# A change to a kernel

A Trainium2 kernel in raw Bass. Each change is traced through the code before it is run; then its result is given, and at the end why.

## The inputs

From the reference program:

~~~python
D_MODEL = 1024
BATCH = 1
SEQ = 2048
DEPTH = 1
MLA_HEADS = 8
MLA_Q_RANK = 256
MLA_KV_RANK = 128
MLA_NOPE_DIM = 64
MLA_ROPE_DIM = 32
MLA_QK_DIM = MLA_NOPE_DIM + MLA_ROPE_DIM
MLA_V_DIM = 64
MLA_WIDTH = MLA_HEADS * MLA_V_DIM
DSA_HEADS = 8
DSA_KV_HEADS = 2
DSA_HEAD_DIM = 64
DSA_WIDTH = DSA_HEADS * DSA_HEAD_DIM
DSA_ROT_DIM = DSA_HEAD_DIM // 4
IDX_HEADS = 8
IDX_DIM = 32
IDX_ROT_DIM = IDX_DIM // 4
INDEX_TOPK_MAX = 256
ROPE_THETA = 500000.0
Q_BLOCK = 128
NORM_EPS = 1e-6
IN_SPLITS = (
    MLA_Q_RANK, MLA_KV_RANK, MLA_ROPE_DIM, MLA_WIDTH,
    DSA_HEADS * DSA_HEAD_DIM, DSA_KV_HEADS * DSA_HEAD_DIM,
    DSA_KV_HEADS * DSA_HEAD_DIM, DSA_WIDTH,
    IDX_HEADS * IDX_DIM, IDX_DIM, IDX_HEADS,
    D_MODEL, D_MODEL,
)
D_IN = sum(IN_SPLITS)
N_MIXERS = 4
EPS = 1e-6
NEG = -1e30
BIG = 1e30
T5_BUCKETS = 32
T5_MAX_DIST = 128
ATTN_HEADS = 16
HEAD_DIM = D_MODEL // ATTN_HEADS
KV_HEADS = 4
GQA = ATTN_HEADS // KV_HEADS
SWA_WINDOW = 128
RWKV_HEAD = 64
def setup_inputs(seed=0):
    out = dict(first_inputs(seed))
    for name, value in second_inputs(seed + 1).items():
        if name != "x":
            out[name + "_2"] = value
    return out
def setup_inputs(seed=0):
    import zlib
    import numpy as np
    out = dict(_drawn_inputs(seed))
    spreads = {}
    factors = {'norm_gain': 8.0,
     'b_merge': 8.0,
     'mla_q_norm': 8.0,
     'mla_kv_norm': 8.0,
     'mla_q_gain': 8.0,
     'mla_k_gain': 8.0,
     'dsa_q_gain': 8.0,
     'dsa_k_gain': 8.0,
     'norm_g_2': 5.798,
     'a_sinks_2': 64.0}
    for name, (base, spread) in spreads.items():
        noise = np.random.default_rng([zlib.crc32(name.encode()), seed]).standard_normal(out[name].shape)
        drawn = base * np.exp(spread * noise) if base else spread * noise
        out[name] = __import__('jax').numpy.asarray(drawn.astype(out[name].dtype))
    for name, factor in factors.items():
        out[name] = (out[name] * factor).astype(out[name].dtype)
    return out
~~~

## The kernel

This version passes the check below. Parts that the changes do not touch are left out, as marked.

~~~python
import math
from contextlib import ExitStack
import numpy as np
import concourse.bass as bass
from concourse import mybir
from concourse.alu_op_type import AluOpType as ALU
F32 = mybir.dt.float32
F32R = mybir.dt.float32r
BF16 = mybir.dt.bfloat16
I32 = mybir.dt.int32
ACT = mybir.ActivationFunctionType
AX = mybir.AxisListType
P = 128
T = 2048
NT = T // P
D = 1024
KD = D // P
GT = 512
NG = T // GT
EPS = 1e-6
H = 8
QK, NOPE, ROPE_M = 96, 64, 32
HD = 64
KV = 2
# ... lines 25 to 32 left out
WH, WKV, WG = 16, 4, 4
# ... lines 34 to 48 left out
class Space:
    def __init__(self, nc, *ranges):
        self.nc, self.ranges = nc, [list(r) for r in ranges]
    def __call__(self, name, shape, dtype=F32):
        size = -(-math.prod(shape[1:]) * (2 if dtype == BF16 else 4) // 32) * 32
        for r in self.ranges:
            if r[1] - r[0] >= size:
                r[0] += size
                return self.nc.alloc_sbuf_tensor_at(name, shape, dtype, offset=r[0] - size)
        raise ValueError(f"no room for {name}")
# ... lines 59 to 91 left out
def stage_front(nc, sem, ident, a, h_dram, qkT, qbT, kbT, qiT, kiT, va, vb, wi, bias, mla):
# ... lines 93 to 95 left out
    place = lambda t, b: 6 * t + BLOCKS.index(b)
    S = 4
    stores_of = lambda z: 96 if BLOCKS[z % 6] == 5 else 32
    stored_until = lambda z: sum(stores_of(y) for y in range(z % S, z, S))
    with ExitStack() as c:
        sb = lambda n, s, d=F32: c.enter_context(nc.sbuf_tensor(f"b_{n}", s, d))
        wh = [sb(f"wh{x}", [P, KD, w], F32R) for x, (_, w) in enumerate(PARTS)]
        wl = [sb(f"wl{x}", [P, KD, w], F32R) for x, (_, w) in enumerate(PARTS)]
        uqs = [sb(f"uq_{n}", [P, 2, H * QK], F32R) for n in ("hi", "lo")]
        ukvs = [sb(f"ukv_{n}", [P, D], F32R) for n in ("hi", "lo")]
        xt = sb("xt", [P, 2, D])
# ... lines 107 to 129 left out
        ss, ms, sd, rs = (sb(n, [P, NT]) for n in ("ss", "ms", "sd", "rs"))
# ... lines 131 to 144 left out
        const_in, gain_in, pos_in, freq_made, w_hi, w_lo, trig_r, trig, ident_made = (
# ... lines 146 to 148 left out
        w_in = sem("b_w_in", n_raw)
        x_in, h_stored = sem("b_x_in", 2), sem("b_h_stored", 2)
# ... lines 151 to 399 left out
        def _(dve):
# ... lines 401 to 503 left out
            def split_up():
                for n in range(n_w, n_raw):
                    k = n - n_w
                    dve.wait_ge(w_hi, 3 * KD + k + 1)
                    hi, lo, src = ((uqs[0][:, k], uqs[1][:, k], raw[n % slots][:, 0:H * QK]) if k < 2 else
# ... lines 509 to 717 left out
class Attention:
# ... lines 719 to 731 left out
    def pool_start(self, pool): ...
    def wait_bias(self, dve, n, s): ...
    def place_probs(self, space, r):
# ... lines 735 to 740 stand in the diff
    r, c = 0, 0
    for n, u in enumerate(units):
        at.append([])
        covers.append([])
        for s, keys in enumerate(u["keys"]):
# ... lines 746 to 754 left out
    return max(place for place, (j, s0) in enumerate(unit["blocks"]) if s0 <= s)
# ... lines 756 to 759 left out
    half = -(-keys // (2 * P)) * P
# ... lines 761 to 765 left out
        for place, (j, s0) in enumerate(u["blocks"]):
# ... lines 767 to 769 left out
    pieces, at, begin = [], 0, -trail
# ... lines 771 to 807 left out
def stage_attention(nc, sem, tag, ident, layer, space):
    units = layer.units
    R, S = layer.small, layer.split_ring
# ... lines 811 to 817 left out
    n_b = [sum(len(u["blocks"]) for u in units[:n]) for n in range(len(units) + 1)]
# ... lines 819 to 822 left out
    with ExitStack() as c:
        sb = lambda n, s, d=F32: space(f"{tag}_{n}", s, d)
# ... lines 825 to 837 left out
        p_o = c.enter_context(nc.psum_tensor(f"{tag}_p_o", [P, 2, GT], F32))
        scored, moved, shifted, exped, turned, hi_done, lo_done, multiplied, inverted, inv_turned, spread_done, weighed, out_done = (
# ... lines 840 to 850 stand in the diff
            return rooms[r][:, c0 + k0:c0 + k0 + w]
        @block.sync
        def _(sp):
            ahead = layer.ahead
            for n in range(ahead):
                layer.load(sp, n)
            for n in range(len(units)):
                if n + ahead < len(units):
                    layer.load(sp, n + ahead)
                if n >= 1:
                    sp.wait_ge(out_done, n)
# ... lines 862 to 872 stand in the diff
            i = 0
            behind = []
            def multiply():
                n, place, j, s0 = behind.pop(0)
                b = n_b[n] + place
                if place == 0:
                    layer.wait_values(pe, n)
# ... lines 880 to 884 left out
                hi, lo = th[:, b % S, s0 * P:GT], tl[:, b % S, s0 * P:GT]
# ... lines 886 to 937 left out
        def _(dve):
            layer.dve_start(dve)
            i = 0
            for step in steps:
# ... lines 942 to 960 left out
                elif step[0] == "B":
# ... lines 962 to 969 left out
                    if place == 0:
# ... lines 971 to 976 left out
                        nc.vector.reciprocal(inv[:, n % 2], sums[:, n % R, 0]).then_inc(inverted, 1)
                elif step[0] == "O":
                    n = step[1]
                    dve.wait_ge(multiplied, n_b[n + 1])
                    dve.wait_ge(spread_done, n + 1)
                    if not layer.packed:
                        if n >= 2:
                            dve.wait_ge(stored[n % 2], 16 * (n // 2))
                        nc.vector.tensor_tensor(ot[:, n % 2], p_o[0:HD, n % 2], spread[0:HD, n % 2],
                                                ALU.mult).then_inc(out_done, 1)
                        continue
                    if n >= 2:
# ... lines 989 to 994 stand in the diff
            for step in steps:
                if step[0] == "E":
                    _, n, s, e = step
                    k0, w = exp_pieces(units[n], s, layer.exp_width)[e]
                    act.wait_ge(shifted, n_sub(n, s) + 1)
                    if n >= R and s == 0:
                        act.wait_ge(inverted, n - R + 1)
                    nc.scalar.activation(probs(n, s, k0, w), probs(n, s, k0, w), ACT.Exp, bias=shift[:, n % R, s:s + 1],
                                         scale=layer.scale, accum_out=sums[:, n % R, e, s:s + 1]).then_inc(exped, 1)
                elif step[0] == "B":
                    _, n, place, j, s0 = step
                    b = n_b[n] + place
                    act.wait_ge(turned, b + 1)
                    if b >= S:
                        act.wait_ge(multiplied, b - S + 1)
                    nc.scalar.activation(th[:, b % S, s0 * P:GT], p_t[:, ring(n, place), s0 * P:GT],
                                         ACT.Copy).then_inc(hi_done, 1)
                elif step[0] == "V":
                    n = step[1]
                    act.wait_ge(inv_turned, n + 1)
                    if n >= 2:
# ... lines 1016 to 1021 stand in the diff
            n_shifted = n_totaled = 0
            for step in steps:
                if step[0] == "S" and step[6]:
# ... lines 1025 to 1027 left out
                    pool.wait_ge(moved, piece[n, s, ch] + 1)
                    if n >= R:
                        pool.wait_ge(exped, n_exp[n - R, s])
                    if ch:
                        nc.gpsimd.tensor_scalar(shift[:, n % R, s:s + 1], m, maxes[:, n % R, s, ch - 1:ch],
                                                -layer.scale, ALU.max, ALU.mult).then_inc(shifted, 1)
                    else:
                        nc.gpsimd.tensor_scalar(shift[:, n % R, s:s + 1], m, -layer.scale, None,
                                                ALU.mult).then_inc(shifted, 1)
                elif step[0] == "B" and step[2] == 0 and halved(step[1]):
                    n = step[1]
                    n_totaled += 1
# ... lines 1040 to 1045 stand in the diff
                    if n_totaled:
                        pool.wait_ge(totaled, n_totaled)
                    pool.wait_ge(weighed, n + 1)
                    if n >= 1:
                        pool.wait_ge(out_done, n)
                    nc.gpsimd.tensor_copy(lower[:], halves[HD:P, n % 2]).then_inc(lowered, 1)
                    pool.wait_ge(lowered, n + 1)
                    if n >= 2:
                        pool.wait_ge(stored[n % 2], 16 * (n // 2))
                    nc.gpsimd.tensor_tensor(ot[:, n % 2], halves[0:HD, n % 2], lower[:],
                                            ALU.add).then_inc(out_done, 1)
class Mla(Attention):
    scale = QK ** -0.5
    tag = "mla"
    def __init__(self, nc, qkT, va, oT, bias_job, at, lo_odd):
        self.nc, self.qkT, self.va, self.oT, self.bias_job, self.at = nc, qkT, va, oT, bias_job, at
        self.of = [(h, NG - 1 - g if h % 2 else g) for h in range(H) for g in range(NG)]
        self.units = [dict(keys=[P * (NG * g + s + 1) for s in range(4)],
                           blocks=[(j, max(0, j - 4 * g)) for j in range(4 * g + 4)])
                      for _, g in self.of]
        pairs = {("hi", 0): at, ("hi", 1): at + 7 * H_HALF // 4, ("lo", 0): at + H_HALF, ("lo", 1): lo_odd}
        self.q, self.k = ([[nc.alloc_sbuf_tensor_at(f"mla_{x}_{half}{p}", [QK, T], F32R,
                                                    offset=pairs[half, p] + H_HALF // 8 * z) for p in range(2)]
# ... lines 1069 to 1074 stand in the diff
    def setup(self, nc, sem, space, sems):
        sb = lambda n, s, d=F32: space(f"mla_{n}", s, d)
        self.sems = sems
# ... lines 1078 to 1098 left out
            sp.wait_ge(self.sems["multiplied"], self.sems["n_b"][n])
            self.index_in.load_h(sp, 0)
    def sync_end(self, sp):
        self.bias_job.finish(sp)
# ... lines 1103 to 1116 left out
            sp.wait_ge(self.sems["multiplied"], self.sems["n_b"][NG * (h - 1)])
        for half in range(2):
# ... lines 1119 to 1152 left out
H_HALF = NT * KD * P * 4
# ... lines 1154 to 1157 left out
def index_steps(tiles, chunks):
# ... lines 1159 to 1166 left out
    steps, given = [("W", 0), ("W", 1)], 0
# ... lines 1168 to 1183 left out
        before, after = tiles[n - 1] if n else None, tiles[n - 2] if n >= 2 else None
# ... lines 1185 to 1196 left out
        for place, _, step in sorted(marks):
# ... lines 1198 to 1210 left out
class IndexInputs:
    def __init__(self, nc, space, at, qiT, kiT, wi, h_dram, w_in, b_merge):
        self.nc, self.qiT, self.kiT, self.wi, self.h_dram, self.w_in, self.b_merge = (
            nc, qiT, kiT, wi, h_dram, w_in, b_merge)
        self.hT = [nc.alloc_sbuf_tensor_at(f"i_hT_{n}", [P, NT, KD, P], F32R, offset=at + H_HALF * x)
                   for x, n in enumerate(("hi", "lo"))]
        sb = lambda n, s, d=F32: space(f"i_{n}", s, d)
# ... lines 1218 to 1226 left out
        self.g_stored = [nc.alloc_semaphore(name=f"i_g_stored{x}") for x in range(2)]
        self.m_stored = nc.alloc_semaphore(name="i_m_stored")
# ... lines 1229 to 1235 left out
        for half in range(2):
# ... lines 1237 to 1257 left out
def stage_index(nc, sem, ident, given, space, mask, gates, after):
    with ExitStack() as c:
        sb = lambda n, s, d=F32: space(f"i_{n}", s, d)
# ... lines 1261 to 1291 left out
        w_hi, w_split, filled, evacuated = (sem(f"i_{n}") for n in ("w_hi", "w_split", "filled", "evacuated"))
        stored, g_stored, q_later = given.m_stored, given.g_stored, sem("i_q_later", 2)
        consts, scored, relued, summed, masked, started, signed, stepped, counted, turned, made, fixed = (
# ... lines 1295 to 1301 left out
        place = {t: x for x, t in enumerate(tiles)}
# ... lines 1303 to 1546 left out
class Dsa(Attention):
    scale = HD ** -0.5
    tag = "dsa"
    rooms = (4 * T, 5 * T)
    def __init__(self, nc, qbT, kbT, vb, mask, oT, early, late):
        self.nc, self.qbT, self.kbT, self.vb, self.mask, self.oT = nc, qbT, kbT, vb, mask, oT
        self.k_hi = early("dsa_k_hi", [P, KV, T], F32R)
        self.q = early("dsa_q", [P, 2, H, P], F32R)
        self.m = early("dsa_mask", [P, 2, T], BF16)
        self.k_lo = late("dsa_k_lo", [P, KV, T], F32R)
# ... lines 1557 to 1562 stand in the diff
        self.sems = sems
    pieces = (slice(0, GT), slice(GT, T))
    def load_early(self, sp):
# ... lines 1566 to 1569 left out
    def load_late(self, sp):
        for x, at in enumerate(self.pieces):
            self.load_keys(sp, x, self.k_lo, 1)
            sp.dma_start(self.v[:, at.start // P:at.stop // P].bitcast(F32),
                         self.vb[at].rearrange("(j p) (g e) -> p j g e", p=P, g=KV)).then_inc(self.kv_in[x], 16)
    def load_keys(self, sp, x, dst, half):
        at = self.pieces[x]
# ... lines 1577 to 1585 left out
        sp.wait_ge(self.sems["moved"], self.sems["n_s"][KV * (t - 1)])
        self.load_queries(sp, t)
    def load_queries(self, sp, t):
        at, keys = slice(t * P, (t + 1) * P), P * (t + 1)
        for half in range(2):
# ... lines 1591 to 1593 left out
        sp.dma_start(self.m[:, t % 2, 0:keys], self.mask[at, 0:keys]).then_inc(self.m_in[t % 2], 16)
    def wait_scores(self, pe, n):
        t = n // KV
        pe.wait_ge(self.q_in[t % 2], 32 * (t // 2 + 1))
        if n in (0, 4 * KV):
            pe.wait_ge(self.kv_in[n // (4 * KV)], 16 * 5)
    def wait_values(self, pe, n): ...
# ... lines 1601 to 1609 stand in the diff
        t, g = n // KV, n % KV
        q = self.q[:, t % 2, 4 * g + s]
        self.nc.tensor.matmul(out, q, self.k_hi[:, g, k0:k0 + w], start=True, stop=False)
        return self.nc.tensor.matmul(out, q, self.k_lo[:, g, k0:k0 + w], start=False, stop=True)
    def bias(self, n, s, k0, w):
        return self.m[:, n // KV % 2, k0:k0 + w]
    def values(self, n, j):
        return self.v[:, j, n % KV]
    def store(self, n):
        t, g = n // KV, n % KV
# ... lines 1620 to 1637 left out
        sb = lambda n, s: ctx.enter_context(self.nc.sbuf_tensor(f"t_{n}", s, F32))
        self.hot, self.tab = sb("hot", [32, 3 * P]), sb("tab", [32, WH])
        self.ps = ps
        self.loaded, self.product, self.filled = (sem(f"t_{n}") for n in ("loaded", "product", "filled"))
# ... lines 1642 to 1657 left out
        self.stored = sem("t_stored")
# ... lines 1659 to 1666 left out
CHUNKS = 3
# ... lines 1668 to 1701 left out
        for half in range(2):
# ... lines 1703 to 1707 left out
def stage_banded(nc, sem, ident, x1, rs, band, spread, hT, oT, at, final):
# ... lines 1709 to 1715 left out
    with ExitStack() as c:
        space = Space(nc, (at + 6 * BAND_W + 8192, nc.sbuf_usable_end))
        sb = lambda n, s, d=F32: space(f"win_{n}", s, d)
        wh, wl, xt, gain, sink, x_in, const_in = (band.wh, band.wl, band.xt, band.gain, band.sink, band.x_in,
# ... lines 1720 to 1741 left out
        p_o = c.enter_context(nc.psum_tensor("win_p_o", [P, GT], F32))
        w_in_done = sem("win_w_in", KD // 2)
        x_stored, stored = (sem(f"win_{n}", 2) for n in ("x_stored", "stored"))
# ... lines 1745 to 1756 stand in the diff
        raw_of = lambda k: raw[k // 2][:, k % 2 * GT:(k % 2 + 1) * GT]
        tile_of = lambda u: u // WKV
        slots_of = lambda t: ([3] if t >= 3 else []) + [0] if t % 3 == 0 else [t % 3]
        first_key = lambda u: P if tile_of(u) == 0 else 0
        def free(eng, use):
            eng.wait_ge(released[ring[use] % 3], ring[use] // 3 + 1)
        def is_turned(eng, use):
            eng.wait_ge(turned, ring[use] + 1)
        @block.sync
        def _(sp):
# ... lines 1767 to 1800 left out
            for p in range(2):
                sp.wait_ge(stored[p], 16 * UNITS // 2)
        @block.gpsimd
        def _(pool):
# ... lines 1805 to 1807 left out
            def store_x(t):
                for half in range(2):
                    free(pool, ("X", t, half))
# ... lines 1811 to 1820 stand in the diff
                if u >= 3:
                    pool.wait_ge(exped, 4 * (u - 3) + 4)
                nc.gpsimd.tensor_tensor(sink_arg[:, u % 3], sink[:, h:h + 4], shift[:, u % 3], ALU.add)\
                    .then_inc(sink_shifted, 1)
            def add_sinks(u):
                pool.wait_ge(exped, 4 * u + 4)
                if u >= 3:
                    pool.wait_ge(inverted, u - 2)
                nc.gpsimd.tensor_tensor(total[:, u % 3], sums[:, u % 3], e_sink[:, u % 3], ALU.add)\
                    .then_inc(summed, 1)
            def normalise(u):
                pool.wait_ge(inverted, u + 1)
# ... lines 1833 to 1840 stand in the diff
                i, g = divmod(m, WKV)
                if 0 <= m - 4 < UNITS:
                    sink_argument(m - 4)
                if 0 <= m - 5 < UNITS:
                    add_sinks(m - 5)
                    normalise(m - 5)
# ... lines 1847 to 1853 stand in the diff
        def _(pe):
            def turn(use):
                kind, t, j = use
                r = ring[use]
                if kind == "X":
                    pe.wait_ge(x_normed, t + 1)
                    blocks = [xt[:, t % 2, (4 * j + x) * P:(4 * j + x + 1) * P] for x in range(4)]
# ... lines 1861 to 2034 left out
        def _(dve):
            def evacuate(t, ch):
                use = CHUNKS * t + ch
                p = p_p[:, use % 2]
                if ch == 0:
                    dve.wait_ge(v_hi, t + 1)
                    src, hi, lo = p[:, 4 * HD:], v[:, t % 4, :, 0:HD], v[:, t % 4, :, HD:P]
                else:
                    dve.wait_ge(q_hi, 2 * t + ch)
                    src, hi, lo = p, qs[:, ch - 1, :, 0:HD], qs[:, ch - 1, :, HD:P]
# ... lines 2045 to 2132 left out
BAND_W = 16384
class BandInputs:
    def __init__(self, nc, ctx, at, x1, gain, sinks, w_qkv):
        self.x1, self.gain_dram, self.sinks, self.w_qkv = x1, gain, sinks, w_qkv
        self.gain = ctx.enter_context(nc.sbuf_tensor("win_gain", [P, KD], F32))
        self.sink = ctx.enter_context(nc.sbuf_tensor("win_sink", [P, WH], F32))
        self.wh, self.wl = ([nc.alloc_sbuf_tensor_at(f"win_w{half}{ch}", [P, KD, GT], F32R,
                                                     offset=at + BAND_W * (2 * ch + x)) for ch in range(CHUNKS)]
                            for x, half in enumerate("hl"))
# ... lines 2142 to 2152 stand in the diff
        self.o, self.gate = (nc.alloc_sbuf_tensor_at(f"m_{n}", [P, 2, 4, 2 * P], F32, offset=at + 8192 * x)
                             for x, n in enumerate(("o", "gate")))
        self.x = nc.alloc_sbuf_tensor_at("m_x", [P, 2, D], F32, offset=at + 16384)
        self.junk = nc.alloc_sbuf_tensor_at("m_junk", [P, D], F32, offset=at + 24576)
        self.merged = nc.alloc_sbuf_tensor_at("m_merged", [P, KD, 2 * P], F32, offset=at - 8192)
# ... lines 2158 to 2163 stand in the diff
        at = slice(g * 2 * P, (g + 1) * 2 * P)
        sp.dma_start(self.o[:, y], self.sources[y].rearrange("(k p) t -> p k t", p=P)[:, :, at])\
# ... lines 2166 to 2171 stand in the diff
        return self.early[n] if n < len(self.early) else self.raw[(n - len(self.early)) % len(self.raw)]
    def load_first(self, sp):
        self.load_branch(sp, 0)
# ... lines 2175 to 2177 left out
            self.load_branch(sp, n)
def stage_merge(nc, sem, given, gates, w_out, residual, out, rs, at, band):
    GO = 2 * P
# ... lines 2181 to 2195 stand in the diff
        merged = given.merged
        ah = sb("ah", [P, KD, GO], F32R)
        al = sb("al", [P, KD, GO], F32R)
        ss, ms, sd = (sb(n, [P, NT]) for n in ("ss", "ms", "sd"))
        p_b = c.enter_context(nc.psum_tensor("m_p_b", [P, 4, 2, GO], F32))
# ... lines 2201 to 2211 stand in the diff
        early = len(given.early)
        band_raw = [y.rearrange("p k t -> p (k t)") for y in (o[:, 0], o[:, 1], gate[:, 0], gate[:, 1])]
        band_part = lambda n: band_raw[n // 2 % 4][:, n % 2 * GT:(n % 2 + 1) * GT]
        def halves_of(n):
            if n < KD:
                return tuple(y[:, n].rearrange("p x k f -> p (x k f)") for y in (bh, bl))
            return wh[:, n - KD], wl[:, n - KD]
        @block.sync
        def _(sp):
            def load_w(n):
                sp.wait_ge(w_lo, n - early + 1 if n < early + len(raw) else n - len(raw) + 1)
                if n < KD:
                    given.load_branch(sp, n)
# ... lines 2225 to 2230 stand in the diff
            def load_m(n):
                g, q = divmod(n, 4)
                if n >= 2:
                    sp.wait_ge(summed, 2 * n - 2)
                for y in range(2):
                    r = 1024 * (y + 1) + 2 * q * P
                    sp.dma_start(m[:, n % 2, y], gates[r:r + 2 * P].rearrange("(f p) t -> p f t", p=P)[:, :, tok(g)])\
                        .then_inc(m_in[n % 2], 16)
            def load_x(t):
                if t >= 2:
                    sp.wait_ge(stored[t % 2], 16 * (t // 2))
                    sp.wait_ge(squared, t - 1)
# ... lines 2243 to 2277 left out
                    load_x(t + 2)
            sp.wait_ge(summed, KD * n_groups)
            band.load_x(sp, 0)
# ... lines 2281 to 2288 stand in the diff
                for f in range(KD):
                    if g == 0:
                        pe.wait_ge(w_lo, f + 1)
                    if KD * g + f >= 4:
                        pe.wait_ge(weighed, KD * g + f - 3)
                    for y in range(2):
                        if f == 0:
                            pe.wait_ge(o_lo, 2 * g + y + 1)
                        for k in range(KO):
                            last = mm3(nc.tensor, p_b[:, f % 4, y], (bh[:, f, y, k], bl[:, f, y, k]),
                                       (oh[:, y, k], ol[:, y, k]), start=k == 0, stop=k == KO - 1)
# ... lines 2300 to 2321 left out
        def _(act):
            def round_weights(n):
                act.wait_ge(w_in[n], 16)
                nc.scalar.activation(halves_of(n)[0], given.place(n), ACT.Copy).then_inc(w_hi, 1)
            def round_o(g):
                for y in range(2):
                    act.wait_ge(gated, 2 * g + y + 1)
                    if g >= 1:
                        act.wait_ge(branched, KD * g)
                    nc.scalar.activation(oh[:, y], o[:, y], ACT.Copy).then_inc(o_hi, 1)
# ... lines 2332 to 2338 left out
            def square(t):
# ... lines 2340 to 2342 left out
                else:
                    act.wait_ge(w_lo, 2 * KD)
                nc.scalar.activation(junk[:], x[:, t % 2], ACT.Square, accum_out=ss[:, t:t + 1]).then_inc(squared, 1)
                act.wait_ge(meaned, t + 1)
                nc.scalar.activation(sd[:, t:t + 1], ms[:, t:t + 1], ACT.Sqrt).then_inc(rooted, 1)
            def round_band(ch):
                if ch == 0:
                    act.wait_ge(band.const_in, 32)
                    act.wait_ge(branched, KD * n_groups)
                for k in range(KD):
                    n = KD * ch + k
# ... lines 2354 to 2361 stand in the diff
            round_a(0)
            for n in range(KD, 2 * KD):
                round_weights(n)
            for g in range(1, n_groups + 1):
                if g + 1 < n_groups:
                    round_o(g + 1)
                if g == n_groups - 1:
                    round_band(0)
                square(2 * g - 2)
                if g < n_groups:
                    round_a(g)
                if g == n_groups - 1:
                    round_band(1)
# ... lines 2375 to 2384 stand in the diff
                dve.wait_ge(w_hi, n + 1)
                hi, lo = halves_of(n)
                nc.vector.tensor_tensor(lo, given.place(n), hi.bitcast(F32), ALU.subtract).then_inc(w_lo, 1)
            def gate_group(g):
                for y in range(2):
                    dve.wait_ge(o_in[y], 32 * (g + 1))
                    nc.vector.tensor_tensor(o[:, y], o[:, y], gate[:, y], ALU.mult).then_inc(gated, 1)
            def weigh(g, f):
                n, c = KD * g + f, 4 * g + f // 2
                dve.wait_ge(branched, n + 1)
                dve.wait_ge(m_in[c % 2], 32 * (c // 2 + 1))
# ... lines 2396 to 2403 left out
            def split_a(g):
                for q in range(4):
                    dve.wait_ge(a_hi, 4 * g + q + 1)
                    y = slice(2 * q, 2 * q + 2)
                    nc.vector.tensor_tensor(al[:, y], merged[:, y], ah[:, y].bitcast(F32),
                                            ALU.subtract).then_inc(a_lo, 1)
            def add(t):
                dve.wait_ge(x_in[t % 2], 16 * (t // 2 + 1))
                dve.wait_ge(filled, t + 1)
                nc.vector.tensor_tensor(x[:, t % 2], p_y[:, t % 2].rearrange("p a b -> p (a b)"), x[:, t % 2],
                                        ALU.add).then_inc(added, 1)
            def mean(t):
                dve.wait_ge(squared, t + 1)
                nc.vector.tensor_scalar(ms[:, t:t + 1], ss[:, t:t + 1], 1.0 / D, EPS, ALU.mult,
# ... lines 2418 to 2424 stand in the diff
                    dve.wait_ge(band_hi, n + 1)
# ... lines 2426 to 2433 stand in the diff
                weigh(0, n - early)
                split_weights(n)
            for f in range(KD - early, KD):
                if f == KD // 2:
                    gate_group(1)
                weigh(0, f)
            split_a(0)
            for n in range(KD, 2 * KD):
                split_weights(n)
# ... lines 2443 to 2461 left out
def stage_final(nc, sem, given, x1, w_out, final_gain, out, at):
    GO = 2 * P
    n_groups = T // GO
    BANKS = KD // 2
    with ExitStack() as c:
        space = Space(nc, (at + 6 * BAND_W + 16384, nc.sbuf_usable_end))
        sb = lambda n, s, d=F32: space(f"f_{n}", s, d)
        zh, zl, hs, a, x, h_in, a_in = given.zh, given.zl, given.hs, given.a, given.x, given.h_in, given.a_in
        oh = sb("oh", [P, KD, D], F32R)
        ol = sb("ol", [P, KD, D], F32R)
# ... lines 2472 to 2476 left out
        ss, ms, sd, fs = (sb(n, [P, NT]) for n in ("ss", "ms", "sd", "fs"))
        p_z = c.enter_context(nc.psum_tensor("f_p_z", [P, BANKS, 2, GO], F32))
        p_y = c.enter_context(nc.psum_tensor("f_p_y", [P, 2, 2, GT], F32))
        w_in = sem("f_w_in", KD)
        r_in, stored = (sem(f"f_{n}", 2) for n in ("r_in", "stored"))
# ... lines 2482 to 2636 left out
def program(nc, a, out):
    with ExitStack() as c:
        sem = Sems(nc)
# ... lines 2640 to 2651 left out
        rs = c.enter_context(nc.sbuf_tensor("rs_2", [P, NT], F32))
        with ExitStack() as c1:
# ... lines 2654 to 2656 left out
            index_in = IndexInputs(nc, rest, at, qiT, kiT, wi, h_dram, a["w_in"][0],
                                   a["b_merge"][0].rearrange("a n -> (a n)"))
            kept = rest.ranges[0][0]
            mla = Mla(nc, qkT, va, oaT, bias, at, kept)
# ... lines 2661 to 2663 left out
            stage_attention(nc, sem, "mla", ident, mla, Space(nc, (kept + H_HALF // 4, end)))
            sem.end_stage()
        piece = H_HALF // 4
        dsa = Dsa(nc, qbT, kbT, vb, mask, obT, Space(nc, (at, at + piece), (at + H_HALF, at + H_HALF + piece)),
                  Space(nc, (at + piece, at + 2 * piece), (at + H_HALF + piece, at + H_HALF + 2 * piece)))
        stage_index(nc, sem, ident, index_in, Space(nc, (kept, end)), mask, gates, dsa)
        sem.end_stage()
        dsa_space = Space(nc, (at + 2 * piece, at + H_HALF), (at + H_HALF + 2 * piece, end))
        w_in, qkv = a["a_w_in_2"][0], (WH + 2 * WKV) * HD
        band_space = c.enter_context(ExitStack())
        band = BandInputs(nc, band_space, -(-(nc.sbuf_base + 128) // 64) * 64, x1, a["norm_g_2_p"], a["a_sinks_2"][0],
                          a["w_qkv_p"])
# ... lines 2676 to 2682 stand in the diff
        sem.end_stage()
        stage_banded(nc, sem, ident, x1, rs, band, spread, h2T, o2T, at, final)
        sem.end_stage()
        stage_final(nc, sem, final, x1, a["a_w_out_2"][0], a["final_g_2"], out[0], at)
        sem.end_stage()
def front_layouts(given):
    by_part = lambda x, n: np.ascontiguousarray(x.reshape(n, P).T)
    w = given["w_in"][0]
    packed = np.zeros((3, KD, P, GT), w.dtype)
    for part, (columns, _) in enumerate(PARTS):
        for c0, n, at in columns:
# ... lines 2694 to 2704 left out
_INS = ["x", "positions", "norm_gain", "w_in", "b_merge", "mla_q_norm", "mla_w_uq", "mla_kv_norm",
# ... lines 2706 to 2708 left out
def kernel(**inputs):
# ... lines 2710 to 2712 left out
    given = {name: np.ascontiguousarray(inputs[name]) for name in _INS}
# ... lines 2714 to 2724 left out
~~~

## The check

Each version is built for the chip and then run in the instruction-level simulator with its race detector on. The run must end, and the outputs must be finite and agree with the reference within bounds. A version can fail by a data race, a semaphore race, a deadlock, NaN or inf, wrong values, a read of memory that it has not written, or a refusal by the build. The simulator fills memory that was never written with NaN and refuses most reads of bytes that still belong to an earlier tile.

## Change 1, to the kernel above

~~~diff
--- before.py
+++ after.py
@@ -735,6 +735,9 @@
         return space(f"{self.tag}_probs{r}", [P, self.rooms[r]])
     def sync_unit(self, sp, n): ...
     def sync_end(self, sp): ...
+    def act_end(self, act): ...
+    def dve_end(self, dve): ...
+    def pool_last(self, pool): ...
     rooms = (4 * T, 4 * T)
 def probs_places(units, rooms):
     at, covers, live = [], [], []
@@ -840,11 +843,11 @@
             sem(f"{tag}_{n}") for n in ("scored", "moved", "shifted", "exped", "turned", "hi_done",
                                         "lo_done", "multiplied", "inverted", "inv_turned", "spread_done",
                                         "weighed", "out_done"))
-        stored, lowered, totaled = sem(f"{tag}_stored", 2), sem(f"{tag}_lowered"), sem(f"{tag}_totaled")
+        stored, lowered, totaled = layer.stored, sem(f"{tag}_lowered"), sem(f"{tag}_totaled")
         n_s = [sum(-(-k // GT) for u in units[:n] for k in u["keys"]) for n in range(len(units) + 1)]
         output_read = weighed if layer.packed else out_done
         layer.setup(nc, sem, space, dict(exped=exped, inverted=inverted, multiplied=multiplied, moved=moved,
-                                            lo_done=lo_done, n_b=n_b, n_s=n_s, stored=stored))
+                                            lo_done=lo_done, n_b=n_b, n_s=n_s, scored=scored, turned=turned))
         block = c.enter_context(nc.Block())
         def probs(n, s, k0, w):
             r, c0 = places[n][s]
@@ -862,11 +865,9 @@
                     sp.dma_start(layer.store(n - 1), ot[:, (n - 1) % 2]).then_inc(stored[(n - 1) % 2], 16)
                 layer.sync_unit(sp, n)
             n = len(units) - 1
+            layer.sync_end(sp)
             sp.wait_ge(out_done, n + 1)
             sp.dma_start(layer.store(n), ot[:, n % 2]).then_inc(stored[n % 2], 16)
-            for p in range(2):
-                sp.wait_ge(stored[p], 16 * len(range(p, len(units), 2)))
-            layer.sync_end(sp)
         @block.tensor
         def _(pe):
             layer.pe_start(pe)
@@ -989,6 +990,7 @@
                         dve.wait_ge(out_done, n - 1)
                     nc.vector.tensor_tensor(halves[:, n % 2], p_o[:, n % 2], spread[:, n % 2],
                                             ALU.mult).then_inc(weighed, 1)
+            layer.dve_end(dve)
         @block.scalar
         def _(act):
             layer.act_start(act)
@@ -1016,6 +1018,7 @@
                         act.wait_ge(output_read, n - 1)
                     nc.scalar.activation(spread[:, n % 2], p_t[:, ring(n, len(units[n]["blocks"]))],
                                          ACT.Copy).then_inc(spread_done, 1)
+            layer.act_end(act)
         @block.gpsimd
         def _(pool):
             layer.pool_start(pool)
@@ -1040,6 +1043,8 @@
                     pool.wait_ge(exped, n_exp[n, 3])
                     nc.gpsimd.tensor_tensor(sums[:, n % R, 0], sums[:, n % R, 0], sums[:, n % R, 1],
                                             ALU.add).then_inc(totaled, 1)
+                    if n == len(units) - 1:
+                        layer.pool_last(pool)
                 elif step[0] == "O" and layer.packed:
                     n = step[1]
                     pool.wait_ge(shifted, n_shifted)
@@ -1069,6 +1074,7 @@
                            for half in ("hi", "lo")] for z, x in enumerate("qk"))
         self.v = nc.alloc_sbuf_tensor_at("mla_v", [P, 2, NT, P], F32R, offset=at + H_HALF // 4)
         self.first_in = [nc.alloc_semaphore(name=f"mla_first_in{g}") for g in range(NG)]
+        self.stored = [nc.alloc_semaphore(name=f"mla_stored{p}") for p in range(2)]
     def place_probs(self, space, r):
         return self.nc.alloc_sbuf_tensor_at(f"mla_probs{r}", [P, 4 * T], F32,
                                             offset=self.at + (5 * r + 2) * H_HALF // 4 - r * H_HALF // 2)
@@ -1557,6 +1563,7 @@
         self.v = late("dsa_v", [P, NT, KV, P], F32R)
         self.q_in, self.m_in, self.kv_in = ([nc.alloc_semaphore(name=f"dsa_{n}{x}") for x in range(count)]
                                             for n, count in (("q_in", 2), ("m_in", 2), ("kv_in", 2)))
+        self.stored = [nc.alloc_semaphore(name=f"dsa_stored{p}") for p in range(2)]
         self.units = [dict(keys=[P * (t + 1)] * 4, blocks=[(j, 0) for j in range(t + 1)])
                       for t in range(NT) for g in range(KV)]
     def setup(self, nc, sem, space, sems):
@@ -1601,9 +1608,22 @@
     def sync_unit(self, sp, n):
         if n == 4 * KV:
             for p in range(2):
-                sp.wait_ge(self.sems["stored"][p], 16 * KV)
+                sp.wait_ge(self.mla_stored[p], 16 * (NG * H // 2))
+                sp.wait_ge(self.stored[p], 16 * KV)
             self.index_in.wait_gates(sp)
             self.merge_in.load_first(sp)
+    def pool_last(self, pool):
+        self.merge_in.gate_first(pool)
+    def act_end(self, act):
+        self.wait_all_read(act)
+        self.merge_in.round_first(act)
+    def dve_end(self, dve):
+        self.wait_all_read(dve)
+        self.merge_in.split_first(dve)
+    def wait_all_read(self, eng):
+        eng.wait_ge(self.sems["scored"], self.sems["n_s"][-1])
+        eng.wait_ge(self.sems["turned"], self.sems["n_b"][-1])
+        eng.wait_ge(self.sems["moved"], self.sems["n_s"][-1])
     def wait_bias(self, dve, n, s):
         dve.wait_ge(self.m_in[n // KV % 2], 16 * (n // KV // 2 + 1))
     def scores(self, out, n, s, k0, w):
@@ -1745,12 +1765,13 @@
         z_hi, z_lo = sem("win_z_hi"), sem("win_z_lo")
         released = sem("win_released", 3)
         (bias_in, w_hi, w_split, x_hi, projected, k_dup, v_hi, q_hi, evacuated, turned, k_hi,
-         scored, moved, shifted, sink_shifted, exped, p_hi, multiplied, summed, inverted, x_normed, normed, lowered,
+         scored, moved, shifted, sink_shifted, exped, p_hi, multiplied, summed, inverted, normed, lowered,
          out_done) = (
             sem(f"win_{n}") for n in
             ("bias_in", "w_hi", "w_split", "x_hi", "projected", "k_dup", "v_hi", "q_hi",
              "evacuated", "turned", "k_hi", "scored", "moved", "shifted", "sink_shifted", "exped", "p_hi",
-             "multiplied", "summed", "inverted", "x_normed", "normed", "lowered", "out_done"))
+             "multiplied", "summed", "inverted", "normed", "lowered", "out_done"))
+        x_normed = band.x_normed
         block = c.enter_context(nc.Block())
         last_slot, late = 12 * NT + 2, CHUNKS - 1
         raw = [probs[:, x].rearrange("p h k -> p (h k)") for x in range(3)] + [ot[:].rearrange("p a n -> p (a n)")]
@@ -1811,10 +1832,6 @@
                 for half, src in ((0, xh), (1, xl)):
                     pool.dma_start(hT[half, :, :, t * P:(t + 1) * P], src[:, t % 2].bitcast(F32))\
                         .then_inc(x_stored[t % 2], 16)
-            def normalise_x(t):
-                pool.wait_ge(x_in[t % 2], 16 * (t // 2 + 1))
-                nc.gpsimd.tensor_scalar(xt[:, t % 2], xt[:, t % 2], rs[:, t:t + 1], None, ALU.mult)\
-                    .then_inc(x_normed, 1)
             def sink_argument(u):
                 h = 4 * (u % WKV)
                 pool.wait_ge(shifted, u + 1)
@@ -1833,8 +1850,6 @@
                 y = probs[:, u % 3, :, first_key(u):]
                 nc.gpsimd.tensor_tensor(y, y, inv[:, u % 3].unsqueeze(2).broadcast_to([P, 4, 2 * P - first_key(u)]),
                                         ALU.mult).then_inc(normed, 1)
-            normalise_x(0)
-            normalise_x(1)
             pool.wait_ge(const_in, 32)
             store_x(0)
             for m in range(UNITS + 5):
@@ -1847,7 +1862,7 @@
                 if g == 2 and i + 1 < NT:
                     store_x(i + 1)
                 if g == 0 and 2 <= i + 1 < NT:
-                    normalise_x(i + 1)
+                    band.normalise_x(pool, i + 1, rs)
             for p in range(2):
                 pool.wait_ge(x_stored[p], 32 * NT // 2)
         @block.tensor
@@ -2142,11 +2157,19 @@
         self.xt = nc.alloc_sbuf_tensor_at("win_xt", [P, 2, D], F32, offset=at + 2 * CHUNKS * BAND_W)
         self.const_in = nc.alloc_semaphore(name="win_const_in")
         self.x_in = [nc.alloc_semaphore(name=f"win_x_in{x}") for x in range(2)]
+        self.x1_stored = [nc.alloc_semaphore(name=f"m_stored{x}") for x in range(2)]
+        self.x_normed = nc.alloc_semaphore(name="win_x_normed")
+        self.nc = nc
     def load_consts(self, sp):
         sp.dma_start(self.gain[:], self.gain_dram).then_inc(self.const_in, 16)
         sp.dma_start(self.sink[:], self.sinks.partition_broadcast(P)).then_inc(self.const_in, 16)
     def load_x(self, sp, t):
+        sp.wait_ge(self.x1_stored[t % 2], 16 * (t // 2 + 1))
         sp.dma_start(self.xt[:, t % 2], self.x1[t * P:(t + 1) * P, :]).then_inc(self.x_in[t % 2], 16)
+    def normalise_x(self, pool, t, rs):
+        pool.wait_ge(self.x_in[t % 2], 16 * (t // 2 + 1))
+        self.nc.gpsimd.tensor_scalar(self.xt[:, t % 2], self.xt[:, t % 2], rs[:, t:t + 1], None, ALU.mult)\
+            .then_inc(self.x_normed, 1)
 class MergeInputs:
     def __init__(self, nc, at, oaT, obT, gates, w_branch):
         self.sources, self.gates, self.w_branch = (oaT, obT), gates, w_branch
@@ -2158,6 +2181,14 @@
         spare = self.merged[:].rearrange("p k t -> p (k t)")
         self.raw = [self.x[:, 0], self.x[:, 1], self.junk[:]]
         self.early = self.raw + [spare[:, 0:D], spare[:, D:2 * D]]
+        self.bh, self.bl = (nc.alloc_sbuf_tensor_at(f"m_b{half}", [P, KD, 2, 4, P], F32R, offset=at - 11 * BAND_W + 32768 * x)
+                            for x, half in enumerate("hl"))
+        self.oh, self.ol = (nc.alloc_sbuf_tensor_at(f"m_o{half}", [P, 2, 4, 2 * P], F32R,
+                                                    offset=at - 11 * BAND_W + 65536 + 8192 * x)
+                            for x, half in enumerate("hl"))
+        self.nc = nc
+        self.w_hi, self.w_lo, self.gated, self.o_hi, self.o_lo = (
+            nc.alloc_semaphore(name=f"m_{n}") for n in ("w_hi", "w_lo", "gated", "o_hi", "o_lo"))
         self.o_in = [nc.alloc_semaphore(name=f"m_o_in{x}") for x in range(2)]
         self.w_in = [nc.alloc_semaphore(name=f"m_w_in{x}") for x in range(2 * KD)]
     def load_o(self, sp, g, y):
@@ -2166,6 +2197,25 @@
             .then_inc(self.o_in[y], 16)
         sp.dma_start(self.gate[:, y], self.gates[y * 512:(y + 1) * 512].rearrange("(k p) t -> p k t", p=P)[:, :, at])\
             .then_inc(self.o_in[y], 16)
+    def gate_first(self, pool):
+        for y in range(2):
+            pool.wait_ge(self.o_in[y], 32)
+            self.nc.gpsimd.tensor_tensor(self.o[:, y], self.o[:, y], self.gate[:, y], ALU.mult).then_inc(self.gated, 1)
+    def round_first(self, act):
+        act.wait_ge(self.w_in[0], 16)
+        self.nc.scalar.activation(self.bh[:, 0].rearrange("p x k f -> p (x k f)"), self.place(0),
+                                  ACT.Copy).then_inc(self.w_hi, 1)
+        for y in range(2):
+            act.wait_ge(self.gated, y + 1)
+            self.nc.scalar.activation(self.oh[:, y], self.o[:, y], ACT.Copy).then_inc(self.o_hi, 1)
+    def split_first(self, dve):
+        dve.wait_ge(self.w_hi, 1)
+        hi, lo = (x[:, 0].rearrange("p x k f -> p (x k f)") for x in (self.bh, self.bl))
+        self.nc.vector.tensor_tensor(lo, self.place(0), hi.bitcast(F32), ALU.subtract).then_inc(self.w_lo, 1)
+        for y in range(2):
+            dve.wait_ge(self.o_hi, y + 1)
+            self.nc.vector.tensor_tensor(self.ol[:, y], self.o[:, y], self.oh[:, y].bitcast(F32),
+                                         ALU.subtract).then_inc(self.o_lo, 1)
     def load_branch(self, sp, n):
         sp.dma_start(self.place(n), self.w_branch[n]).then_inc(self.w_in[n], 16)
     def place(self, n):
@@ -2181,15 +2231,13 @@
     n_groups = T // GO
     KO = 4
     with ExitStack() as c:
-        space = Space(nc, (at, at + 5 * BAND_W), (at + 6 * BAND_W, at + 11 * BAND_W - 8192), (at + 5 * BAND_W, at + 6 * BAND_W),
+        space = Space(nc, (at + 81920, at + 5 * BAND_W), (at + 6 * BAND_W, at + 11 * BAND_W - 8192), (at + 5 * BAND_W, at + 6 * BAND_W),
                       (at + 11 * BAND_W + 28672, nc.sbuf_usable_end))
         o, gate, x, junk, raw, o_in, w_in = (given.o, given.gate, given.x, given.junk, given.raw, given.o_in,
                                              given.w_in)
         sb = lambda n, s, d=F32: space(f"m_{n}", s, d)
-        bh = sb("bh", [P, KD, 2, KO, P], F32R)
-        bl = sb("bl", [P, KD, 2, KO, P], F32R)
-        oh = sb("oh", [P, 2, KO, GO], F32R)
-        ol = sb("ol", [P, 2, KO, GO], F32R)
+        bh, bl, oh, ol = given.bh, given.bl, given.oh, given.ol
+        w_hi, w_lo, gated, o_hi, o_lo = given.w_hi, given.w_lo, given.gated, given.o_hi, given.o_lo
         m = sb("m", [P, 2, 2, 2, GO])
         wh = sb("wh", [P, KD, D], F32R)
         wl = sb("wl", [P, KD, D], F32R)
@@ -2201,11 +2249,11 @@
         p_y = c.enter_context(nc.psum_tensor("m_p_y", [P, 2, 2, GT], F32))
         n_band = 2 * KD // 2
         band_in, band_hi, band_lo = sem("m_band_in", n_band), sem("m_band_hi"), sem("m_band_lo")
-        m_in, x_in, stored = (sem(f"m_{n}", 2) for n in ("m_in", "x_in", "stored"))
-        (w_hi, w_lo, gated, o_hi, o_lo, branched, weighed, summed, a_hi, a_lo, filled, added, squared, meaned,
-         rooted) = (
-            sem(f"m_{n}") for n in ("w_hi", "w_lo", "gated", "o_hi", "o_lo", "branched", "weighed", "summed", "a_hi",
-                                    "a_lo", "filled", "added", "squared", "meaned", "rooted"))
+        m_in, x_in = (sem(f"m_{n}", 2) for n in ("m_in", "x_in"))
+        stored, inverted = band.x1_stored, sem("m_inverted")
+        (branched, weighed, summed, a_hi, a_lo, filled, added, squared, meaned, rooted) = (
+            sem(f"m_{n}") for n in ("branched", "weighed", "summed", "a_hi", "a_lo", "filled", "added", "squared",
+                                    "meaned", "rooted"))
         block = c.enter_context(nc.Block())
         rows = lambda t: slice(t * P, (t + 1) * P)
         tok = lambda g: slice(g * GO, (g + 1) * GO)
@@ -2225,6 +2273,8 @@
                 else:
                     sp.dma_start(given.place(n), w_out[rows(n - KD), :]).then_inc(w_in[n], 16)
             def load_o(g):
+                for p in range(2):
+                    sp.wait_ge(given.ob_stored[p], 16 * (NT * KV // 2 - (2 if g < n_groups - 1 else 0)))
                 for y in range(2):
                     sp.wait_ge(o_lo, 2 * g - 1 + y)
                     given.load_o(sp, g, y)
@@ -2281,8 +2331,6 @@
             band.load_x(sp, 1)
             store(NT - 2)
             store(NT - 1)
-            for p in range(2):
-                sp.wait_ge(stored[p], 16 * (NT // 2))
         @block.tensor
         def _(pe):
             def branch(g):
@@ -2354,8 +2402,6 @@
                     act.wait_ge(band_in[n // 2], 16)
                     nc.scalar.activation(band.wh[ch][:, k], band_part(n), ACT.Copy,
                                          scale=band.gain[:, k:k + 1]).then_inc(band_hi, 1)
-            round_weights(0)
-            round_o(0)
             for n in range(1, KD):
                 round_weights(n)
             round_o(1)
@@ -2375,10 +2421,13 @@
                 square(2 * g - 1)
         @block.gpsimd
         def _(pool):
-            for n in range(2 * n_groups):
+            for n in range(2, 2 * n_groups):
                 pool.wait_ge(o_hi, n + 1)
                 nc.gpsimd.tensor_tensor(ol[:, n % 2], o[:, n % 2], oh[:, n % 2].bitcast(F32),
                                         ALU.subtract).then_inc(o_lo, 1)
+            pool.wait_ge(inverted, 2)
+            for t in range(2):
+                band.normalise_x(pool, t, rs)
         @block.vector
         def _(dve):
             def split_weights(n):
@@ -2418,7 +2467,7 @@
                                         ALU.add).then_inc(meaned, 1)
             def invert(t):
                 dve.wait_ge(rooted, t + 1)
-                nc.vector.reciprocal(rs[:, t:t + 1], sd[:, t:t + 1])
+                nc.vector.reciprocal(rs[:, t:t + 1], sd[:, t:t + 1]).then_inc(inverted, 1)
             def split_band(ch):
                 for k in range(KD):
                     n = KD * ch + k
@@ -2426,8 +2475,6 @@
                     nc.vector.scalar_tensor_tensor(out=band.wl[ch][:, k], in0=band_part(n),
                                                    scalar=band.gain[:, k:k + 1], in1=band.wh[ch][:, k].bitcast(F32),
                                                    op0=ALU.mult, op1=ALU.subtract).then_inc(band_lo, 1)
-            split_weights(0)
-            gate_group(0)
             for n in range(1, early):
                 split_weights(n)
             for n in range(early, KD):
@@ -2676,7 +2723,7 @@
         at = -(-nc.sbuf_base // 64) * 64
         merge_in = MergeInputs(nc, at + 11 * BAND_W, oaT, obT, gates, a["w_branch_p"])
         final = FinalInputs(nc, at, band, w_in[:, qkv:qkv + D], h2T, o2T)
-        dsa.merge_in, dsa.index_in = merge_in, index_in
+        dsa.merge_in, dsa.index_in, dsa.mla_stored, merge_in.ob_stored = merge_in, index_in, mla.stored, dsa.stored
         stage_attention(nc, sem, "dsa", ident, dsa, dsa_space)
         sem.end_stage()
         stage_merge(nc, sem, merge_in, gates, a["w_out"][0], a["x"][0], x1, rs, at, band)
~~~

### Trace

**1. Hunks in order.**
- a. Empty hooks `act_end`, `dve_end`, `pool_last`.
- b. `stored` becomes `layer.stored`, allocated outside `sem`; the dict gains `scored`, `turned`.
- c. Attention SP: the final `stored[p]` waits go; `sync_end` moves ahead of the last store.
- d. The hooks are called on DVE, ACT and Pool (`pool_last` inside the `halved` "B" branch).
- e. `mla_stored`, `dsa_stored` are allocated.
- f. `Dsa.sync_unit` waits on `mla_stored`; new `wait_all_read`.
- g. Banded: `x_normed` comes from `band`; `normalise_x(0)`, `(1)` leave.
- h. `BandInputs`: `x1_stored`, a wait in `load_x`, `normalise_x`.
- i. `MergeInputs`: fixed `bh, bl, oh, ol`, five semaphores, `gate_first`, `round_first`, `split_first`.
- j. Merge: first range emptied, `ob_stored` wait in `load_o`, final `stored` waits go, group-0 steps go, the Pool loop starts at 2, new `inverted`.
- k. `program` wires the semaphores.

**2. Placement.** `MergeInputs` gets `at + 11 * BAND_W`, so `bh` sits at `at`, `bl` at `at+32768`, `oh` at `at+65536`, `ol` at `at+73728`, ending at `at+81920`. The old first range of 81920 bytes held these four exactly (32768·2 + 8192·2). The new range `(at + 81920, at + 5 * BAND_W)` is empty, so merge addresses are unchanged.

**3. Overlap with live DSA buffers.** `H_HALF` = 65536, `piece` = 16384. Taking the two `at` values as close (the first assignment is left out):
- `k_hi` [at, +16384); `k_lo` [+16384, +32768).
- `q` (8192 B) and `m` (8192 B) at [+65536, +81920); `v` at [+81920, +98304).
- `dsa_space` first range [+32768, +65536) is 32768 B; `probs0` of 4T floats is 32768 B and may take it, allocation order left out.

`bh[:, 0]` (4096 B) overlays `k_hi`, `bl[:, 0]` overlays the probs range, `oh` overlays `q`, `ol` overlays `m`. The merge `at` is `sbuf_base` rounded after `gain` and `sink` are allocated, so a small shift between the two `at` values is possible. The band offset `sbuf_base + 128` suggests this was handled, but the deciding lines are left out.

**4. Does `wait_all_read` cover the readers?** `scored ≥ n_s[-1]` closes the PE reads of `q`, `k_hi`, `k_lo`. `moved ≥ n_s[-1]` closes the DVE reads of the mask. `turned ≥ n_b[-1]` closes the transposes of probs, with n_b[-1] = 2·(1+…+16) = 272; each transpose follows its exp. `inv_turned` turns from `inv`, not probs. Step "B" waits `turned, b + 1`, so that counter tracks blocks. Both ACT and DVE wait all three before writing, which closes the overlay for these buffers.

**5. `gate_first` on Pool.** It fires only when `halved(last unit)` holds; unit 31 has 2048 keys, the largest, and the definition of `halved` is left out. It waits `o_in[y] ≥ 32`: two DMAs per y from `load_first` at n = 8, full count of both. No further `o_in` DMA issues until merge. All operands are fp32 SBUF, legal for GpSimd. Its neighbour, the `sums` add, touches other bytes. The `o` and `gate` buffers lie at +180224 and were already loaded during DSA. `gated` goes 1, 2 from Pool; merge DVE continues 3, 4 after the stage end, matching `act.wait_ge(gated, 2 * g + y + 1)` for g = 1.

**6. Deadlock at the DSA end?** ACT waits `w_in[0]` (SP, n = 8) and `gated` (Pool, needing only the SP loads and `exped`). DVE waits `w_hi`, `o_hi` from ACT's tail. Pool's later "O" steps wait `weighed`, issued by DVE before `dve_end`. No cycle forms. Counts on entry to merge: `w_hi` = `w_lo` = 1, `o_hi` = `o_lo` = 2; the Pool loop at n = 2 waits `o_hi ≥ 3`, given by `round_o(1)`.

**7. MLA stores left in flight.** 32 units give 16 stores per parity, 256 = `16 * (NG * H // 2)`. `oaT` is first read in `load_first`, after that wait. The suspicion is the source: the last store reads `ot[:, 1]` in `Space(kept + H_HALF // 4, end)`, and store 30 from `ot[:, 0]` is also unwaited. The next stage allocates `Space(nc, (kept, end))` over the same bytes, and the diff gives `stage_index` no wait on `mla.stored`. The Trainium skill, "DMA: Bandwidth & Descriptors", states that the completion semaphore is the only ordering an author has for a DMA. Any index write onto `ot` bytes before a wait may therefore be unordered. The DSA stage's own space overlaps the region as well, and its `mla_stored` wait comes only at n = 8 on SP. Whether the block end or `sem.end_stage` drains DMAs is left out; the removed waits were the printed lines that ordered these bytes.

**8. DSA stores left in flight.** Store n covers tile n//2, on parity n%2. `load_o(g)` for g < 7 waits 16·14 = 224, the first 14 stores per parity, units up to 27, tiles 0–13; g ≤ 6 needs tiles up to 13. Could several increments meet 224? Store 28 issues after `out_done ≥ 29`, which Pool gives after `stored[0] ≥ 16·14`, so 224 is a settled value. For g = 7 the wait is 256, everything. The DRAM side closes. The SBUF side does not: stores 30, 31 read `ot` in `dsa_space`'s second range (from +98304), and merge's second range starts at `at + 6 * BAND_W` = +98304. There `m`, `wh`, `ah` are written, and PE, ACT and DVE never wait `ob_stored`. The 256 wait comes only at g = 7 on SP, while `wh` (written by ACT at n = 8…15) and `m` are written far earlier. With probs1 (40960 B) and the rings ahead of it, `ot` lies inside +98304…+172032 or the `o` region; the exact offset is left out.

**9. Merge stores left in flight.** `band.load_x(t)` waits `16 * (t // 2 + 1)`: t = 0, 1 wait 16, long met; t = 14, 15 wait 128, the full count. Intermediate values such as 32 were already awaited by merge's `load_x`. DRAM `x1` is ordered. Stores 14, 15 read `m_x` at +196608; banded's space begins at `at + 6 * BAND_W + 8192` and runs to the end, and nothing waits 128 until t = 14. Any banded buffer at those bytes written earlier may be unordered with the read.

**10. Moved normalisation.** Pool waits `inverted ≥ 2`, then `x_in[t] ≥ 16`; `rs[:, 0:2]` is ordered by the new increment. `xt` at +98304 (band base) is loaded after `summed`, as before. `x_normed` = 2 enters banded, where `pe.wait_ge(x_normed, t + 1)` and `normalise_x(i + 1)` from 2 agree.

**11. Weighing.** Counts, addresses and deadlock checks close. What stays open is the same pattern three times: final stores still reading SBUF across a stage end while the next stage reuses the region without waiting the full count. The first met is MLA's `ot` against the index stage's space (step 7), then DSA's `ot` against merge (step 8), then `m_x` (step 9). Each depends on the exact overlap, but three exposures with no printed closing line make a reported data race the likeliest first failure.

Verdict before the run: it fails with a data race (chance of passing: 40 in 100).

### Result

The version failed with a data race.

~~~text
RaceCondition: Serialization hazard (Pool instruction with Q7 core 4 reading SBUF partitions 64-79 then Pool instruction with Q7 core 0 reading SBUF partitions 64-79): the earlier instruction is Pool instruction #1073 and engine Pool is only synchronized with Pool instructions through #1071 when the current instruction issues; two Q7 cores both reading, or both writing, the same 16 SBUF partitions at the same time can corrupt data and hang the Pool engine (seen on trn2 hardware). Make the Pool engine wait for the earlier instruction's completion before it issues the current one.
Earlier instruction:
I-29589 :  PL TensorTensor wait:S[m_o_in1]>=32 out=[dt.float32@m_o_21656_set+1024:[[2048, 128], [1, 1024]]] in=[dt.float32@m_o_21656_set+1024:[[2048, 128], [1, 1024]], dt.float32@m_gate_21657_set+1024:[[2048, 128], [1, 1024]]] op=AluOpType.mult  update:S[m_gated]++1
Current instruction:
I-29594 :  PL TensorCopy wait:S[dsa_out_done]>=30 out=[dt.float32@dsa_lower_21684_set:[[512, 64], [1, 512]]] in=[dt.float32@dsa_halves_21683_set+65536:[[1024, 64], [1, 512]]]  update:S[dsa_lowered]++1
~~~

## Why change 1 failed

Another version passed the same check. Against the failing version:

~~~diff
--- before.py
+++ after.py
@@ -2201,6 +2201,7 @@
         for y in range(2):
             pool.wait_ge(self.o_in[y], 32)
             self.nc.gpsimd.tensor_tensor(self.o[:, y], self.o[:, y], self.gate[:, y], ALU.mult).then_inc(self.gated, 1)
+        pool.wait_ge(self.gated, 2)
     def round_first(self, act):
         act.wait_ge(self.w_in[0], 16)
         self.nc.scalar.activation(self.bh[:, 0].rearrange("p x k f -> p (x k f)"), self.place(0),
~~~

`gate_first` adds two full-width Pool multiplies over `o[:, y]` and `gate[:, y]`, and Pool never waits for them: only ACT waits `gated`. In the second, I-29589, Q7 core 4 reads partitions 64-79. A later Pool instruction, I-29594, is `tensor_copy(lower[:], halves[HD:P, n % 2])`. It moves partitions 64-127 to 0-63, and per the message core 0 reads partitions 64-79. Its `out_done >= 30` means n = 30, so unit 30's "O" step follows unit 31's `pool_last`. Its waits (`shifted`, `totaled`, `weighed`, `out_done`) cover Pool only through #1071; I-29589 is #1073.

The deciding rule comes from the message: two Q7 cores must not both read, or both write, the same 16 partitions at once, even in different tensors. The Trainium skill, "GPSIMD Engine Reference", states that consecutive Pool instructions are no barrier between cores. In the passing kernel those four waits likely covered every earlier Pool instruction before the copy.

The repair's `pool.wait_ge(self.gated, 2)` holds Pool until both multiplies complete, which removes the overlap rather than silencing the check. The message reports corruption and hangs on trn2 hardware; the chip was not run.

The trace in hindsight. The race was forecast by a wrong cause: step 11 blamed unwaited final stores. Step 5 held the real fault. It checked only the preceding `sums` add, closed on "touches other bytes", and skipped the following `tensor_copy` from `halves[HD:P]`. Steps 7, 8 and 9 rested on left-out lines (`sem.end_stage`, the offset of `ot`), and the passing version keeps all three unwaited stores, so the checker raised none; the chip is not run. Step 8's "PE, ACT and DVE never wait `ob_stored`" holds in the printed code. Step 8 is false in placing `ah` in the second range: `m`, `wh` and `wl` (8192 + 2·32768) fill its 73728 bytes, so `ah` goes to the third range, at +81920. Its "tiles 0–13" is right: units 0-27 give tiles 0-13, and the counts 224, 256 and 272 stand. The result settles that `halved` holds for unit 31.

To carry over. When an instruction is added to the GpSimd stream, check whether a later GpSimd instruction has a different Q7 core read, or write, the same 16 SBUF partitions, and whether the stream waits for the new instruction's completion before it. Disjoint tensors do not close that check.
